# A change to a kernel

A Trainium2 kernel in raw Bass. Each change is traced through the code before it is run; then its result is given, and at the end why.

## The inputs

From the reference program:

~~~python
D_MODEL = 2048
BATCH = 1
SEQ = 512
DEPTH = 1
DEC_BATCH = 1
DEC_SEQ = 32
PAST_LEN = 512
CHUNK = 64
MIX_WIDTH = D_MODEL
A_DK = 64
A_DV = 2 * A_DK
A_HEADS = (MIX_WIDTH // 2) // A_DV
B_DH = 64
B_HEADS = (MIX_WIDTH // 2) // B_DH
B_KV_HEADS = B_HEADS // 4
B_GROUP = B_HEADS // B_KV_HEADS
WINDOW = 128
WINDOW_CHUNKS = WINDOW // CHUNK
D_FF = ((11 * D_MODEL // 4) + 127) // 128 * 128
CONV_W = 3
Q_BLOCK = 128
EPS = 1e-6
NEG = -1e30
A_QW = A_HEADS * 2 * A_DK
A_KW = A_HEADS * 2 * A_DK
A_VW = A_HEADS * A_DV
B_QW = B_HEADS * B_DH
B_KW = B_KV_HEADS * B_DH
B_VW = B_KV_HEADS * B_DH
IN_WIDTH = A_QW + A_KW + A_VW + B_QW + B_KW + B_VW
IN_SPLITS = [A_QW, A_QW + A_KW, A_QW + A_KW + A_VW, A_QW + A_KW + A_VW + B_QW,
             A_QW + A_KW + A_VW + B_QW + B_KW]
kernel_name = 'hybrid_diffattn_sinkswa_convffn_stream'
~~~

The reference program's inputs, by name, type and shape:

~~~text
x_prompt: float32 [1, 512, 2048]
x_sample: float32 [1, 32, 2048]
cache_a_k: float32 [1, 1, 512, 8, 128]
cache_a_v: float32 [1, 1, 512, 8, 128]
cache_b_k: float32 [1, 1, 128, 4, 64]
cache_b_v: float32 [1, 1, 128, 4, 64]
state_conv: float32 [1, 1, 2, 11264]
c_prompt: float32 [1, 2048]
c_sample: float32 [1, 2048]
w_mod: float32 [1, 2048, 12288]
b_mod: float32 [1, 12288]
g_attn: float32 [1, 2048]
w_in: float32 [1, 2048, 4608]
lambda_q1: float32 [1, 64]
lambda_k1: float32 [1, 64]
lambda_q2: float32 [1, 64]
lambda_k2: float32 [1, 64]
subln_g: float32 [1, 128]
sinks: float32 [1, 16]
w_out: float32 [1, 2048, 2048]
g_ffn: float32 [1, 2048]
w_up: float32 [1, 2048, 11264]
conv_w: float32 [1, 3, 11264]
conv_b: float32 [1, 11264]
w_down: float32 [1, 5632, 2048]
g_final: float32 [2048]
~~~

## The kernel

This version passes the check below. Parts that the changes do not touch are left out, as marked.

~~~python
from contextlib import ExitStack
import concourse.bass as bass
from concourse import mybir
F32 = mybir.dt.float32
F32R = mybir.dt.float32r
ALU = mybir.AluOpType
ACT = mybir.ActivationFunctionType
P = 128
D = 2048
KT = D // P
TP, TS = 512, 32
T = TP + TS
QT = TP // P
H0 = T // 2
HALF = [(0, H0), (H0, T - H0)]
PIECES = [[(0, H0, 0)], [(H0, TP - H0, 0), (TP, TS, 1)]]
BLK = 8
CW = BLK * P
NR = 4
NW = 4
PAST = 512
CHUNK = 64
A_HEADS, A_DK, A_DV = 8, 64, 128
# ... lines 24 to 26 left out
DFF = 5632
FT = DFF // P
GRP = 4
# ... lines 30 to 33 left out
LOWEST = -3.0e38
ZSLABS = 36
ZH = 2 * ZSLABS
OH = 2 * KT
# ... lines 38 to 44 stand in the diff
EG = 512
EGT = EG // P
E_GROUPS = MOD_EARLY // EGT
EK = CW // EG
EPG = KT // EK
EC = E_GROUPS * EPG
# ... lines 51 to 62 left out
TURNS = [(h, i) for h in range(A_HEADS) for i in range(6)]
# ... lines 64 to 72 left out
    for u, first in ((0, 54), (1, 56), (2, 58), (4, 66), (5, 68), (6, 70)):
# ... lines 74 to 80 left out
    for hf in range(ZH):
# ... lines 82 to 106 left out
def pv_blocks(t):
# ... lines 108 to 116 left out
    first = (P, 0, 0, [(129 * e, P, "new", 0, 64 * e, 64, 64 * e, P * e) for e in range(2)])
# ... lines 118 to 123 left out
for _k, (_hf, _p, _n, _t, _x) in enumerate(SLOTS):
# ... lines 125 to 135 left out
def next_ahead(k):
    t = SLOTS[k + 1][3] if k + 1 < len(SLOTS) else None
    return t if t is not None and scored_ahead(t) else None
def prev_out(k, back):
    t = SLOTS[k - back][3] if k >= back else None
    return t if t is not None and has_out(t) else None
X_AT = 8
# ... lines 143 to 153 stand in the diff
    c = [n for n, h in enumerate(LATE_AT) if h == hf]
    if parts == 1:
        return c[:1], c[1:]
    return (c[:1] if part == 0 else c[1:] if part == 1 else []), []
def early_tile(g):
    return (SC_A if g % 2 else SH_A) + EGT * (g // 2)
STREAM = [("e", _e) for _e in range(EC)] + [("w", 0), ("w", 1)]
for _hf in range(ZH + OH):
    _late = [("mod", _n) for _n, _h in enumerate(LATE_AT) if _h == _hf]
    STREAM += _late[:1]
# ... lines 164 to 184 stand in the diff
def build(nc, A, O):
    w_in, w_out, w_mod = A["w_in"][0], A["w_out"][0], A["w_mod"][0]
    w_up, w_down = A["w_up"][0], A["w_down"][0]
    scratch = nc.dram_tensor("x_transposed", (KT, P, T), F32, kind="Internal").ap()
    ctx = ExitStack()
    with ctx:
        def on(stack, name, shape, dt=F32):
            return stack.enter_context(nc.sbuf_tensor(name, shape, dt))
        def sem(name):
            return ctx.enter_context(nc.semaphore(name))
        w_raw = [on(ctx, f"w_raw{i}", [P, CW]) for i in range(NR)]
        w_hi = [on(ctx, f"w_hi{i}", [P, CW], F32R) for i in range(NW)]
        w_lo = [on(ctx, f"w_lo{i}", [P, CW], F32R) for i in range(NW)]
        cols = on(ctx, "cols", [P, 9, P])
        mod = on(ctx, "mod", [P, MOD_TILES, 2])
        cs = on(ctx, "cs", [P, KT, 2])
        ident = on(ctx, "ident", [P, P])
        ones = on(ctx, "ones", [P, P])
# ... lines 203 to 206 left out
        CT, BT, GT, CONV_W, CONV_B, STATE = 0, 1, 2, 3, 6, 7
# ... lines 208 to 232 left out
        past_kT = on(st1, "past_kT", [P, 4 * P])
        scores = [on(st1, f"scores{i}", [P, 1024]) for i in range(2)]
        probsT = on(st1, "probsT", [P, 512])
        o_raw = on(st1, "o_raw", [P, P])
# ... lines 237 to 245 stand in the diff
        gsub = on(st1, "gsub", [P, P])
        st1.close()
        st2 = ExitStack()
        x1 = on(st2, "x1", [P, KT, T])
        st3 = st2
        ext = [on(st3, f"ext{i}", [P, TP + 2 * (TS + 2)]) for i in range(2)]
        cv = [on(st3, f"cv{i}", [P, T + 2]) for i in range(2)]
        n2_st = ExitStack()
        n2_sq, n2_acc, n2_rstd = [on(n2_st, f"n2_{x}", [P, T]) for x in ("sq", "acc", "rstd")]
        n2_st.close()
        y_hi = [on(st3, "y_hi0", [P, GRP, T], F32R)]
        y_lo = [on(st3, "y_lo0", [P, GRP, T], F32R)]
# ... lines 258 to 265 stand in the diff
        h2_t, h2_h = (lambda i, b=b: b[i % 2][:, H0 * (i // 2 % 2):H0 * (i // 2 % 2) + H0] for b in (cv, ext))
        f_sq, f_sum = cv, ext[1][:, 0:T]
        ps = ctx.enter_context(nc.psum_tensor("ps", [P, 8, 512], F32))
        psw = ps[:, :, :].rearrange("p b n -> p (b n)")
        def bank(b, n=1):
            return psw[:, 512 * b:512 * (b + n)]
        G = [bank(0), bank(1)]
        S = [bank(2, 2), bank(4, 2)]
        def out_bank(hf):
            return bank(hf % (2 if hf < ZH else 4))
# ... lines 276 to 280 left out
        ld_raw = [sem(f"ld_raw{i}") for i in range(NR)]
# ... lines 282 to 284 left out
        m_used, m_late, mod_ok = sem("m_used"), sem("m_late"), sem("mod_ok")
        late_d, late_act, late_p, n_aff2 = sem("late_d"), sem("late_act"), sem("late_p"), sem("n_aff2")
        n_mul, n_aff, n_hi, x_ok = sem("n_mul"), sem("n_aff"), sem("n_hi"), sem("x_ok")
        act_own, dve_own, pool_own = sem("act_own"), sem("dve_own"), sem("pool_own")
        s_hi, s_lo = sem("s_hi"), sem("s_lo")
# ... lines 290 to 298 left out
        u_done, u_ev, c_gate, c_val, c_silu, y_mul, y_hi_ok, y_ok = (
            sem(x) for x in ("u_done", "u_ev", "c_gate", "c_val", "c_silu", "y_mul", "y_hi_ok", "y_ok"))
        d_done, d_ev = sem("d_done"), sem("d_ev")
# ... lines 302 to 319 left out
        def _(sp):
            def slot_free(old):
                if old[0] != "mod":
                    sp.wait_ge(s_lo, old[1] + 1 + (EC if old[0] == "w" else 0))
                else:
                    sp.wait_ge(late_d, LK * (old[1] + 1))
                    sp.wait_ge(late_act, old[1] + 1)
            for r, x in enumerate(STREAM):
                slot = r % NR
                q = (r - X_AT - NR - 5) // 4
                if r % 4 == 1 and 0 <= q < 4:
                    sp.wait_ge(xt_ev, 4 * q + 4)
# ... lines 332 to 335 left out
                dst = w_raw[slot][:, :].rearrange("p (k n) -> p k n", n=P)
                if x[0] == "e":
                    c0, r0 = P * early_tile(x[1] // EPG), EK * P * (x[1] % EPG)
                    sp.dma_start(w_raw[slot][:, :].rearrange("p (k n) -> p k n", n=EG),
                                 w_mod[r0:r0 + EK * P, c0:c0 + EG].rearrange("(k p) n -> p k n", p=P)
                                 ).then_inc(ld_raw[slot], 16)
                elif x[0] == "mod":
                    c0, r0 = P * MOD_EARLY + LG * (x[1] // LPG), LK * P * (x[1] % LPG)
                    sp.dma_start(w_raw[slot][:, :].rearrange("p (k n) -> p k n", n=LG),
                                 w_mod[r0:r0 + LK * P, c0:c0 + LG].rearrange("(k p) n -> p k n", p=P)
                                 ).then_inc(ld_raw[slot], 16)
                elif x[1] < ZH:
                    s, half = x[1] // 2, x[1] % 2
                    at = 0
                    for c0, n in w_in_cols(s):
                        src = w_in[1024 * half:1024 * half + 1024, c0:c0 + n]
# ... lines 352 to 357 stand in the diff
                        sp.dma_start(dst, w_out[0:1024, P * n:P * n + P].rearrange("(k p) n -> p k n", p=P)
                                     ).then_inc(ld_raw[slot], 16)
                    else:
                        for u in range(2):
                            for m in range(2):
                                r0 = 1024 + 512 * m + 256 * u
                                src = w_out[r0:r0 + 256, P * n:P * n + P]
                                sp.dma_start(dst[64 * u:64 * u + 64, 4 * m:4 * m + 4, :],
                                             src.rearrange("(i p) n -> p i n", p=64)
# ... lines 367 to 376 stand in the diff
            def down(c, nth, g, n0_):
                slot = c % NR
                sp.wait_ge(s_lo, nth - NR + 1)
# ... lines 380 to 388 stand in the diff
                        up(6 * jj + n, i * 24 + (SC0 + 16 + 6 * jj + n), (i + 1) * GRP + jj, n % 2, DFF * (n // 2))
                    for n in range(2):
                        down(6 * jj + 4 + n, i * 24 + (SC0 + 16 + 6 * jj + 4 + n), i, 4 * jj + 2 * n)
            for n in range(8):
                down(n, SC0 + 16 + 24 * (NG - 1) + n, NG - 1, 2 * n)
            for t, ready, n in ((0, f_scd, 1), (2, f_sca, 1), (1, f_scd, 2), (3, f_sca, 2)):
                sp.wait_ge(ready, n)
                sp.dma_start(O["y_p"][0, P * t:P * t + P, :], y_nat[:, t, :]).then_inc(store, 16)
            sp.wait_ge(f_scd, 3)
            sp.dma_start(O["y_s"][0], y_nat[0:TS, QT, :]).then_inc(store, 16)
            sp.wait_ge(store, 16 * (QT + 1))
        @block.gpsimd
        def _(pool):
# ... lines 402 to 406 left out
            pool.memset(ones[:, :], 1.0).then_inc(consts, 1)
# ... lines 408 to 413 left out
            pool.tensor_tensor(pair[0:4, :], ident[0:4, 0:2], ident[0:4, 2:4], ALU.add).then_inc(consts, 1)
            tiled = lambda a: a.rearrange("(k p) -> k p", p=P)
            pool.dma_start(rows[0:MOD_TILES, BT, :], tiled(A["b_mod"][0])).then_inc(ld_rows, 16)
# ... lines 417 to 428 left out
            for kt in range(KT):
# ... lines 430 to 432 left out
                pool.tensor_tensor(n0_sq[kt % 2][:, :], xT[:, kt, :], xT[:, kt, :], ALU.mult).then_inc(sq_mul, 1)
# ... lines 434 to 442 left out
            for kt in range(KT):
                pool.tensor_tensor(xT[:, kt, :], xT[:, kt, :], n0_rstd[:, :], ALU.mult).then_inc(n_mul, 1)
# ... lines 445 to 448 left out
            def natural(ki, item):
# ... lines 450 to 453 left out
                if item == "s":
                    lo = 0 if ki < A_HEADS else P - TS
                    for x, b, sm in (("v", v_nat[ki % 2], st_v), ("k", k_nat, st_k)):
                        if ki < A_HEADS:
                            dst = O[f"a{x}_s"][0, 0, :, ki, :]
                        else:
                            m = ki - A_HEADS
                            dst = O[f"b{x}_s"][0, 0, lo:, 2 * m:2 * m + 2, :].rearrange("t h d -> t (h d)")
                        pool.dma_start(dst, b[0:TS, 4 * P:5 * P]).then_inc(sm, 16)
                elif ki < A_HEADS:
                    dst = O[f"a{item}_p"][0, 0, :, ki, :].rearrange("(t p) d -> p t d", p=P)
                    pool.dma_start(dst, buf[:, 0:512].rearrange("p (t d) -> p t d", d=P)).then_inc(sem_, 16)
                else:
                    m = ki - A_HEADS
                    dst = O[f"b{item}_p"][0, 0, :, 2 * m:2 * m + 2, :].rearrange("t h d -> t (h d)")
                    pool.dma_start(dst, buf[:, 384:512]).then_inc(sem_, 16)
# ... lines 470 to 513 left out
            def late_add(n):
                g, p = n // LPG, n % LPG
                if p == 0 and g >= 2:
                    pool.wait_ge(m_late, LGT * (g - 1))
# ... lines 518 to 528 stand in the diff
            table(0)
            next_table, next_pk, next_pv = 1, 1, 1
            for k, (hf, part, parts, t, item) in enumerate(SLOTS):
                pt = prev_out(k, 1)
# ... lines 533 to 556 left out
            pool.wait_ge(t_score, len(TURNS))
# ... lines 558 to 565 left out
            for n in range(LATE1, LATE1 + LATE2):
                late_add(n)
            for kt in range(KT):
                i = KT + kt
                pool.wait_ge(n_mul, KT + i + 1)
# ... lines 571 to 576 stand in the diff
                    pool.tensor_tensor(f_sum, f_sq[0][:, 0:T], f_sq[1][:, 0:T], ALU.add).then_inc(f_add, 1)
                elif kt > 1:
                    pool.wait_ge(f_add, kt - 1)
                    pool.tensor_tensor(f_sum, f_sum, f_sq[kt % 2][:, 0:T], ALU.add).then_inc(f_add, 1)
            pool.wait_ge(uc_ev, 1)
            for r in range(4):
                dst = O["conv_p" if r < 2 else "conv_s"][0, 0, r % 2, :].rearrange("(j p) -> j p", p=P)
                pool.dma_start(dst, u_rows[0:2 * FT, r, :]).then_inc(st_conv, 16)
# ... lines 585 to 587 left out
        def _(act):
# ... lines 589 to 600 left out
            act.activation(cs[:, :, :].rearrange("p k g -> p g k"),
                           cols[:, CT, 0:2 * KT].rearrange("p (g k) -> p g k", g=2), ACT.Silu).then_inc(cs_ok, 1)
# ... lines 603 to 605 left out
            def root(n, dst):
                act.wait_ge(ss_ok, n + 1)
                act.activation(dst, bank(4 if n else 0, 2)[:, 0:T], ACT.Sqrt, bias=eps, scale=1.0 / D).then_inc(sd_ok, 1)
            def hi(c, raw, count):
                act.wait_ge(ld_raw[raw], count)
                act.activation(w_hi[c % NW][:, :], w_raw[raw][:, :], ACT.Copy).then_inc(s_hi, 1)
            def hi_early(c):
                if c >= NW:
                    act.wait_ge(g_done, 2 * ((c - NW) // 2) + 2)
                else:
                    act.wait_ge(m_used, EC - NW + c + 1)
                hi(c, RAW_OF[("w", c)] % NR, LOADED[("w", c)])
            def group_out(g):
# ... lines 619 to 621 left out
                act.activation(mod_rows[g % 2][0:4, :], bank(7 - g % 2)[0:4, :], ACT.Copy).then_inc(e_ev, 1)
# ... lines 623 to 635 left out
            for e in range(EC):
# ... lines 637 to 642 left out
                if 0 <= kt < KT:
                    act.wait_ge(xt_t, kt + 1)
                    act.activation(xT[:, kt, :], bank(2 * (kt % 2), 2)[:, 0:T], ACT.Copy).then_inc(xt_ev, 1)
# ... lines 646 to 648 left out
                if e == SUM_AT + LAG:
                    root(0, n0_rstd[:, :])
                if e in NORM_AT:
                    h_hi(NORM_AT[e])
# ... lines 653 to 665 stand in the diff
                act.wait_ge(t_ttr, t + 1)
                st = stats[:, t % 4, :]
                for np_, _pc, sc, n, _tc, _e, _q, _k, i in segments(t):
                    n += 0 if is_a(t) else 1
# ... lines 670 to 681 left out
            for k, (hf, part, parts, t, item) in enumerate(SLOTS):
                pt, pp = prev_out(k, 1), prev_out(k, 2)
                if t is not None and scored_ahead(t):
                    softmax_exp(t)
                if pt is not None and is_a(pt):
                    act.wait_ge(b6_done, USE6[("p", pt)])
                    if pv_blocks(pt)[0][0] == P:
                        n = P * len(pv_blocks(pt)[0][3])
                        act.activation(probsT[:, 0:n], B6[:, 0:n], ACT.Copy).then_inc(b6_free, 1)
                    else:
                        act.activation(probsT[:, 0:P], B6[:, 0:P], ACT.Copy)
# ... lines 693 to 699 stand in the diff
                                             B7[:, 256 + c:256 + c + n], ACT.Copy)
                    ins.then_inc(t_otev, 1)
                if t is not None and not scored_ahead(t):
                    softmax_exp(t)
                if hf is not None and part == 0 and hf + 2 < FC0:
# ... lines 705 to 708 left out
                if hf is None:
                    for kt in TAIL_SPLITS[k - TAIL]:
                        act.wait_ge(g_done, ZH)
                        act.wait_ge(t_otev, len(OUTS) if kt == KT - 1 else OUT_COUNT[4 * (kt - 8) + 51] if kt >= 8
                                    else OUT_COUNT[6 * kt + 5])
                        act.activation(x_hi[:, kt, :], oT[:, kt, :], ACT.Copy).then_inc(n_hi, 1)
                if pt is not None:
                    act.wait_ge(t_pv, OUT_COUNT[pt])
                    act.wait_ge(t_comb, OUT_COUNT[pt])
                    st = stats[:, pt % 4, :]
                    if is_a(pt):
# ... lines 720 to 722 left out
                        act.activation(square[0:n, :], B7[0:n, 0:P], ACT.Square, scale=inv,
                                       accum_out=st[0:n, 17:18]).then_inc(t_o, 1)
# ... lines 725 to 731 left out
                if item:
# ... lines 733 to 746 left out
                    else:
                        c0 = 0 if ki < A_HEADS else 3 * P
                        act.activation(k_nat[:, c0:512], B6[:, c0:512], ACT.Copy).then_inc(b6_free, 1)
                for n in end:
                    late_mul(n)
            for hf in range(ZH, ZH + OH):
                if hf + 2 < FC0:
                    hi_early(hf + 2)
                for x in late_of(hf, 0, 1):
                    for n in x:
# ... lines 757 to 763 stand in the diff
            hi_ffn((1, None))
            act.wait_ge(g_done, ZH + OH)
            hi_ffn((2, None))
            hi_ffn((3, None))
            root(1, n2_rstd[:, :])
            def h2_affine(i):
                kt, src, dst = i % KT, h2_t(i), h2_h(i)
# ... lines 771 to 774 left out
                act.activation(dst[:, 0:c], src[:, 0:c], ACT.Identity, bias=mod[:, SH_F + kt, 0:1],
                               scale=mod[:, SC_F + kt, 0:1]).then_inc(h2_ok, 1)
# ... lines 777 to 788 left out
            def u_copy(x, h, count):
                act.wait_ge(u_done, count)
                for a, n, g in PIECES[h]:
                    ins = act.activation(ext[x][:, a + 2 + 2 * g:a + 2 + 2 * g + n],
                                         bank(2 * x + h)[:, a - HALF[h][0]:a - HALF[h][0] + n], ACT.Copy)
                ins.then_inc(u_ev, 1)
            def hidden(J, par, jj, f, has_down):
                at = lambda n: (f[0] + n, f[1])
# ... lines 797 to 807 stand in the diff
                    act.wait_ge(c_val, J)
                u_copy(1, 0, J * 4 + (2 if first else 3))
                u_copy(1, 1, J * 4 + 4)
                if has_down:
                    hi_ffn(at(6))
                    hi_ffn(at(7))
                act.wait_ge(c_gate, J + 1)
                act.activation(cv[0][:, :], cv[0][:, :], ACT.Silu).then_inc(c_silu, 1)
                act.wait_ge(y_mul, J + 1)
                for a, n, g in ((0, TP, 0), (TP, TS, 1)):
                    ins = act.activation(y_hi[par][:, jj, a:a + n], cv[1][:, a + 2 * g:a + 2 * g + n], ACT.Copy)
# ... lines 819 to 824 stand in the diff
                        hidden(i * (2 * GRP) + (GRP * (gg + 1) + jj), (gg + 1) % 2, jj,
                               (4 * GRP + 24 * gg + 6 * jj, i), True)
            def squares(kts):
                for kt in kts:
                    act.wait_ge(d_ev, 4 + 8 * GRP * (NG - 1) + 2 * kt + 2)
# ... lines 830 to 865 left out
        def _(dve):
# ... lines 867 to 871 left out
            def row_out(i):
                n = ROW_COUNTS[i]
                dve.wait_ge(rows_t, i + 1)
                dve.tensor_copy(cols[:, i, 0:n], psw[:, 2048 + P * i:2048 + P * i + n]).then_inc(rows_ev, 1)
# ... lines 876 to 912 left out
            def lo(c, raw, nth):
                dve.wait_ge(s_hi, nth + 1)
                dve.tensor_tensor(w_lo[c % NW][:, :], w_raw[raw][:, :], w_hi[c % NW][:, :].bitcast(F32), ALU.subtract
                                  ).then_inc(s_lo, 1)
# ... lines 917 to 961 left out
            lo(0, RAW_OF[("w", 0)] % NR, EC)
            lo(1, RAW_OF[("w", 1)] % NR, EC + 1)
            group_mod(E_GROUPS - 1)
            for kt in range(len(NORM_AT), KT):
# ... lines 966 to 978 stand in the diff
                dve.wait_ge(ld_raw[RAW_OF[x] % NR], LOADED[x])
                if n % LPG == 0 and g >= 2:
                    dve.wait_ge(m_late, LGT * (g - 1))
                if n == LATE1:
                    dve.wait_ge(x_ok, 2 * KT)
                for k in range(LK):
# ... lines 985 to 994 stand in the diff
                dve.wait_ge(g_done, hf + 1)
                x, i = SLABS[hf // 2]
                buf = zq[i % 2] if x == "q" else zk[i % 2] if x == "k" else zv
                a, n = HALF[hf % 2]
                ins = dve.tensor_scalar(buf[:, a:a + n], G[hf % 2][:, 0:n], SCALE if x == "q" else 1.0, None, ALU.mult)
                (late_out(hf) or ins).then_inc(g_free, 1)
            def softmax_max(t):
# ... lines 1002 to 1006 left out
                st, sb, segs = stats[:, t % 4, :], scores[t % 2], segments(t)
# ... lines 1008 to 1011 left out
                for np_, pc, sc, n, tc, e, _q, _k, c in segs:
                    first = LOWEST if is_a(t) else sinks[0:np_, head(e):head(e) + 1]
# ... lines 1014 to 1022 left out
            def combine(t):
                qi, i = TURNS[t]
                dve.wait_ge(t_exp, t + 1)
                st = stats[:, t % 4, :]
# ... lines 1027 to 1044 left out
            for k, (hf, part, parts, t, item) in enumerate(SLOTS):
# ... lines 1046 to 1048 left out
                if hf == 5:
                    dve.wait_ge(ld_sub, 16)
                    dve.tensor_scalar(gsub[:, :], gsub[:, :], 1.0 - LAMBDA_INIT, None, ALU.mult).then_inc(small_ok, 1)
# ... lines 1052 to 1079 left out
                if pt is not None and is_a(pt):
                    dve.wait_ge(t_rstd, OUT_A[pt])
                    n = pv_blocks(pt)[0][0]
                    dve.scalar_tensor_tensor(out=o_norm[0:n, 0:P], in0=o_raw[0:n, :], scalar=stats[0:n, pt % 4, 19:20],
                                             in1=gsub[0:n, :], op0=ALU.mult, op1=ALU.mult).then_inc(t_on_a, 1)
# ... lines 1085 to 1092 left out
            for hf in range(ZH, ZH + OH):
# ... lines 1094 to 1101 left out
                for x in late_of(hf, 0, 1):
                    for c in x:
                        late_sum(c)
                if h:
                    dve.wait_ge(g_free, hf + 1)
                    add_square(n, x1, n2_sq[:, :], n2_acc[:, :])
            dve.wait_ge(g_free, ZH + OH)
# ... lines 1109 to 1114 stand in the diff
            inverse(1, n2_rstd[:, :])
            dve.wait_ge(mod_ok, KT // EGT + 1)
            normalise()
            dve.wait_ge(x_ok, 4 * KT)
            for x in range(2):
                ins = dve.memset(ext[x][:, 0:2], 0.0)
            ins.then_inc(d_ev, 4)
            def conv(x, J, done):
                tile = J + FT * x
                dve.tensor_copy(ext[x][:, TP + 2:TP + 4], cols[:, STATE:STATE + 2, bass.ds(tile, 1)]
                                .rearrange("p a b -> p (a b)")).then_inc(ext_ok, 1)
                dve.wait_ge(ext_ok, J * 2 + (x + 1))
                dve.tensor_copy(u_last[:, bass.ds(tile, 1), :].rearrange("p o (a b) -> p (o a) b", b=2),
                                ext[x][:, TP:TP + 2 * (TS + 2)].rearrange("p (a b) -> p a b", b=TS + 2)[:, :, 0:2])
                w = lambda i: cols[:, CONV_W + i, bass.ds(tile, 1)]
                dve.tensor_scalar(cv[x][:, :], ext[x][:, 2:T + 4], w(2), cols[:, CONV_B, bass.ds(tile, 1)],
                                  ALU.mult, ALU.add).then_inc(cv_ok, 1)
                dve.wait_ge(cv_ok, J * 4 + (2 * x + 1))
                dve.scalar_tensor_tensor(out=cv[x][:, :], in0=ext[x][:, 1:T + 3], scalar=w(1), in1=cv[x][:, :],
                                         op0=ALU.mult, op1=ALU.add).then_inc(cv_ok, 1)
                dve.wait_ge(cv_ok, J * 4 + (2 * x + 2))
                dve.scalar_tensor_tensor(out=cv[x][:, :], in0=ext[x][:, 0:T + 2], scalar=w(0), in1=cv[x][:, :],
                                         op0=ALU.mult, op1=ALU.add).then_inc(done, 1)
            def down_out(q, jj, Jd):
                dve.wait_ge(d_done, Jd * 8 + (q + 1))
# ... lines 1140 to 1150 stand in the diff
                conv(1, J, c_val)
                out = (lambda q: down_out(q, jj, J - GRP)) if has_down else (lambda q: None)
                out(0)
                dve.wait_ge(c_val, J + 1)
                dve.wait_ge(c_silu, J + 1)
                dve.tensor_tensor(cv[1][:, :], cv[0][:, :], cv[1][:, :], ALU.mult).then_inc(y_mul, 1)
# ... lines 1157 to 1162 left out
                dve.wait_ge(y_hi_ok, J + 1)
                for a, n, g in ((0, TP, 0), (TP, TS, 1)):
                    ins = dve.tensor_tensor(y_lo[par][:, jj, a:a + n], cv[1][:, a + 2 * g:a + 2 * g + n],
                                            y_hi[par][:, jj, a:a + n].bitcast(F32), ALU.subtract)
                ins.then_inc(y_ok, 1)
                for q in range(4, 8):
# ... lines 1169 to 1174 stand in the diff
                        hidden(i * (2 * GRP) + (GRP * (gg + 1) + jj), (gg + 1) % 2, jj,
                               (4 * GRP + 24 * gg + 6 * jj, i), True)
            lo_ffn((LAST_DOWN + 2, None))
            lo_ffn((LAST_DOWN + 3, None))
            for n in range(8):
                for q in range(4 * (n % 2), 4 * (n % 2) + 4):
                    down_out(q, n // 2, GRP * (NG - 1) + n // 2)
                for kt in (2 * n, 2 * n + 1):
                    dve.wait_ge(d_ev, 4 + 8 * GRP * (NG - 1) + 2 * kt + 2)
                    if kt >= 2:
                        dve.wait_ge(f_t, kt - 1)
                    dve.tensor_scalar(xg[kt % 2][:, :], x1[:, kt, :], cols[:, GT, 2 * KT + kt:2 * KT + kt + 1], None,
                                      ALU.mult).then_inc(f_mul, 1)
# ... lines 1188 to 1199 left out
        def _(pe):
# ... lines 1201 to 1206 left out
            def sum_squares(n, acc):
# ... lines 1208 to 1210 left out
                pe.matmul(bank(b + 1)[:, 0:TS], ones[:, :], acc[:, TP:T], start=True, stop=True).then_inc(ss_ok, 1)
            def group_columns(g):
# ... lines 1213 to 1215 left out
                for t in range(EGT):
                    col = 2 * (early_tile(g) + t)
                    mm = pe.matmul(bank(5)[:, col:col + 2], mod_rows[g % 2][0:4, P * t:P * t + P], pair[0:4, :],
                                   start=True, stop=True)
                mm.then_inc(e_t, 1)
            pe.wait_ge(c_lo, 1)
            for e in range(EC):
                g, first = e // EPG, e % EPG == 0
# ... lines 1224 to 1227 left out
                pe.wait_ge(s_lo, e + 1)
                for k in range(EK):
                    kt = EK * (e % EPG) + k
                    for part in (w_hi, w_lo):
                        mm = pe.matmul(bank(7 - g % 2)[0:4, :], c_parts[:, kt, :], part[e % NW][:, EG * k:EG * k + EG],
                                       start=(kt == 0 and part is w_hi), stop=(kt == KT - 1 and part is w_lo))
                mm.then_inc(m_used, 1)
# ... lines 1235 to 1251 left out
                if e % EPG == LAG and e >= EPG:
                    group_columns(g - 1)
            group_columns(E_GROUPS - 1)
            def products(out, n, hi_w, lo_w, hi_x, lo_x, first, last):
# ... lines 1256 to 1268 stand in the diff
                for kt in kts:
                    c = 2 * s + kt // BLK
                    if kt == 0:
                        if hf >= 2:
                            pe.wait_ge(g_free, hf - 1 if hf < ZH + 2 else max(hf - 3, ZH))
# ... lines 1274 to 1280 stand in the diff
                        pe.wait_ge(x_ok, (KT if hf else 0) + kt + 1)
                    w = slice(P * (kt % BLK), P * (kt % BLK) + P)
                    mm = products(out_bank(hf), n, w_hi[c % NW][:, w], w_lo[c % NW][:, w], x_hi[:, kt, a:a + n],
                                  x_lo[:, kt, a:a + n], kt == 0, kt == KT - 1)
                    if kt == KT - 1:
                        mm.then_inc(g_done, 1)
            def z_ready(ki_or_qi, what):
                pe.wait_ge(g_free, 2 * SLAB_OF[(what, ki_or_qi)] + 2)
            def score(t):
# ... lines 1290 to 1295 left out
                for np_, pc, _sc, _n, _tc, e, q0, keys, _c in segments(t):
                    r = slice(64 * e, 64 * e + 64)
                    for src, k0, n in keys:
# ... lines 1299 to 1301 left out
                        mm = pe.matmul(S[t % 2][0:np_, pc:pc + n], zq[qi % 2][r, q0:q0 + np_], kk,
                                       start=True, stop=True)
                        pc += n
                mm.then_inc(t_score, 1)
# ... lines 1306 to 1308 left out
            def turn_probs(t):
# ... lines 1310 to 1314 left out
                for np_, _c, _tok, blocks in pv_blocks(t):
                    for sc, n, _src, _tile, _vc, _vn, _oc, tc in blocks:
                        mm = pe.transpose(B6[0:n, tc:tc + np_], scores[t % 2][0:np_, sc:sc + n], ident[0:np_, 0:np_])
                mm.then_inc(b6_done, 1)
            def values(t):
                ki = kv_of(TURNS[t][0])
                pe.wait_ge(b6_free, max(USE6[("p", t)], USE6[("x", ki, "s" if TURNS[t][1] >= 3 else "v")]))
# ... lines 1322 to 1324 left out
                for np_, _c, tok, blocks in pv_blocks(t):
                    if tok == TP:
                        pe.wait_ge(ld_pv, 16 * (ki + 1))
                    for j, (_sc, n, src, tile, vc, vn, oc, tc) in enumerate(blocks):
                        v = (past_v if src == "past" else v_nat[ki % 2])[0:n, P * tile + vc:P * tile + vc + vn]
                        first = j == 0 or blocks[j - 1][6] != oc
                        last = j == len(blocks) - 1 or blocks[j + 1][6] != oc
                        mm = pe.matmul(B7[0:np_, oc:oc + vn], probsT[0:n, tc:tc + np_], v, start=first, stop=last)
                mm.then_inc(t_pv, 1)
            def turn_output(t):
# ... lines 1335 to 1338 left out
                for np_, c, _tok, _b in pv_blocks(t):
                    mm = pe.transpose(B7[:, 256 + c:256 + c + np_], o_norm[0:np_, c:c + P], ident[0:np_, 0:np_])
                mm.then_inc(t_ot, 1)
            def kv_item(ki, x):
                z_ready(ki, "v" if x in "vs" else "k")
                bank6(USE6[("x", ki, x)])
                if x == "v":
                    for t in range(QT):
                        mm = pe.transpose(B6[:, P * t:P * t + P], zv[:, P * t:P * t + P], ident[:, :])
                elif x == "s":
                    pe.transpose(B6[0:TS, 0:P], zv[:, TP:T], ident[:, :])
                    mm = pe.transpose(B6[0:TS, P:2 * P], zk[ki % 2][:, TP:T], ident[:, :])
                elif x == "p":
                    pe.wait_ge(ld_pk, 16 * (ki + 1))
                    for t in range(4 if ki < A_HEADS else 1):
                        mm = pe.transpose(B6[:, P * t:P * t + P], past_k[:, P * t:P * t + P], ident[:, :])
                else:
                    for t in range(0 if ki < A_HEADS else 3, QT):
                        mm = pe.transpose(B6[:, P * t:P * t + P], zk[ki % 2][:, P * t:P * t + P], ident[:, :])
                mm.then_inc(b6_done, 1)
            for k, (hf, part, parts, t, item) in enumerate(SLOTS):
                pt, pp = prev_out(k, 1), prev_out(k, 2)
# ... lines 1361 to 1388 left out
            pe.wait_ge(g_free, ZH + OH)
            def lo_ready(f):
                n, i = f
                pe.wait_ge(s_lo, SC0 + n + 1 if i is None else i * LOOP_CHUNKS + (SC0 + n + 1))
            def up(J, f, x, halves=(0, 1)):
                for h in halves:
# ... lines 1395 to 1400 stand in the diff
                            lo_ready((c, f[1]))
                        if isinstance(J, int) and J == 0 and x == 0:
                            pe.wait_ge(x_ok, 2 * KT + KT * h + kt + 1)
                        w = slice(P * (kt % BLK), P * (kt % BLK) + P)
                        mm = products(bank(2 * x + h), n, w_hi[c % NW][:, w], w_lo[c % NW][:, w], x_hi[:, kt, a:a + n],
                                      x_lo[:, kt, a:a + n], kt == 0, kt == KT - 1)
                    mm.then_inc(u_done, 1)
            def down(Jd, f, par, halves=range(8)):
                for q in halves:
# ... lines 1410 to 1412 left out
                    pe.wait_ge(d_ev, Jd * 8 + (q + 1))
                    a, n = HALF[h]
                    for kt in range(GRP):
                        w = slice(256 * kt + P * nn, 256 * kt + P * nn + P)
                        mm = products(bank(4 + q % 4), n, w_hi[c % NW][:, w], w_lo[c % NW][:, w], y_hi[par][:, kt, a:a + n],
                                      y_lo[par][:, kt, a:a + n], kt == 0, kt == GRP - 1)
                    mm.then_inc(d_done, 1)
            for h in range(2):
                up(0, (0, None), 0, (h,))
                up(0, (0, None), 1, (h,))
            for jj in range(1, GRP):
                up(jj, (4 * jj, None), 0)
                up(jj, (4 * jj, None), 1)
            with pe.Fori(0, (NG - 1) // 2) as i:
                for gg in range(2):
                    for jj in range(GRP):
                        J = i * (2 * GRP) + (GRP * (gg + 1) + jj)
                        f = (4 * GRP + 24 * gg + 6 * jj, i)
                        up(J, f, 0)
                        up(J, f, 1)
                        if jj == 0:
                            pe.wait_ge(y_ok, J)
# ... lines 1435 to 1454 left out
            for t in range(QT + 1):
                n = P if t < QT else TS
                mm = pe.matmul(bank(0)[0:n, t:t + 1], f_sum[:, P * t:P * t + n], ones[:, 0:1], start=True, stop=True)
            mm.then_inc(f_sum_t, 1)
            pe.wait_ge(c_val, FT)
            for r in range(4):
                mm = pe.transpose(bank(3)[0:2 * FT, P * r:P * r + P], u_last[:, :, r], ident[:, :])
            mm.then_inc(uc_t, 1)
# ... lines 1463 to 1470 left out
def kernel(**inputs):
# ... lines 1472 to 1476 left out
    for name in _INS:
        a = np.ascontiguousarray(inputs[name])
        arrays[f"in_{name}"] = a
        A[name] = nc.dram_tensor(f"in_{name}", a.shape, mybir.dt.from_np(a.dtype), kind="ExternalInput").ap()
    for name, shape in _OUTS:
        O[name] = nc.dram_tensor(f"out_{name}", shape, F32, kind="ExternalOutput").ap()
# ... lines 1483 to 1485 left out
~~~

## The check

Each version is built for the chip and then run in the instruction-level simulator with its race detector on. The run must end, and the outputs must be finite and agree with the reference within bounds. A version can fail by a data race, a semaphore race, a deadlock, NaN or inf, wrong values, a read of memory that it has not written, or a refusal by the build. The simulator fills memory that was never written with NaN and refuses most reads of bytes that still belong to an earlier tile. The race detector takes semaphore waits and drains, with what follows from them, as order. Queue order serves between TensorE's matmuls and transposes, except in the row-tile case below; on another engine it does not order a compute instruction's write after an earlier compute instruction's read, whatever the distance. It also counts as data races, when nothing orders them, two engines on one PSUM bank and 32-partition quadrant, reads included; two matmuls from different row tiles of one tiling mode into one bank and quadrant; and two Pool instructions in which different Q7 cores both read or both write the same 16 partitions, the cores being counted from each operand's start partition. A wait on an engine's compute instruction covers its earlier compute instructions. Most reads of SBUF or PSUM bytes last written under another tensor's name are refused, padding included.

## Change 1, to the kernel above

~~~diff
--- before.py
+++ after.py
@@ -38,7 +38,7 @@
 MOD_EARLY = 32
 MOD_TILES = 96
 SH_A, SC_A, GT_A, SH_F, SC_F, GT_F = range(0, MOD_TILES, KT)
-LG = 256
+LG = 512
 LGT = LG // P
 LK = CW // LG
 LPG = KT // LK
@@ -143,11 +143,14 @@
 SUM_AT = X_AT + KT + 2
 LAG = NW
 NORM_AT = {34 + 2 * k if k < 8 else 57 + 2 * (k - 8): k for k in range(12)}
-LATE1 = 24 * LPG
-LATE2 = (MOD_TILES - MOD_EARLY) // LGT * LPG - LATE1
-LATE_AT = [3 + n * 60 // LATE1 for n in range(LATE1)] + [ZH + 1 + n * 28 // LATE2 for n in range(LATE2)]
-SUM_OF = {LATE_AT[LPG * g + LPG - 1] + 2 + t: (g, t) for g in range((LATE1 + LATE2) // LPG) for t in range(LGT)}
-assert len(SUM_OF) == (LATE1 + LATE2) // LPG * LGT and max(SUM_OF) < ZH + OH
+LATE1 = 10 * LPG
+LATE2 = 4 * LPG
+LATE3 = 2 * LPG
+LSUM = 2
+LATE_AT = [2 + n * 48 // LATE1 for n in range(LATE1)] + [ZH + 1 + n * 28 // LATE2 for n in range(LATE2)]
+SUM_OF = {LATE_AT[LPG * g + LPG - 1] + 2 + t: (g, LSUM * t)
+          for g in range((LATE1 + LATE2) // LPG) for t in range(LGT // LSUM)}
+assert len(SUM_OF) == (LATE1 + LATE2) // LPG * LGT // LSUM and max(SUM_OF) < ZH + OH
 def late_of(hf, part, parts):
     if hf is None:
         return [], []
@@ -164,21 +167,34 @@
     if _hf + 2 < ZH + OH:
         STREAM.append(("w", _hf + 2))
     STREAM += _late[1:]
+FC0 = ZH + OH
+HEAD = 4 * GRP
+HEAD_LATE = {}
+for _j in range(GRP):
+    for _q in range(2):
+        HEAD_LATE[_j, _q] = [LATE1 + LATE2 + 4 * _j + 2 * _q + _i for _i in range(2)]
+STREAM += [("w", FC0 + _n) for _n in range(4)]
+for _j in range(GRP):
+    for _q in range(2):
+        if _j:
+            STREAM.append(("w", FC0 + 4 * _j + 2 + _q))
+        STREAM += [("mod", _n) for _n in HEAD_LATE[_j, _q]]
+    if _j + 1 < GRP:
+        STREAM += [("w", FC0 + 4 * _j + 4), ("w", FC0 + 4 * _j + 5)]
 RAW_OF = {x: r for r, x in enumerate(STREAM)}
 def chunk_dmas(c):
     if c < ZH:
         x, qi = SLABS[c // 2]
         return 2 if x == "q" and qi >= A_HEADS else 1
-    return 4 if c % 2 else 1
+    return 4 if c < FC0 and c % 2 else 1
 LOADED = {}
 _count = [0] * NR
 for _r, _x in enumerate(STREAM):
     _count[_r % NR] += 16 * (chunk_dmas(_x[1]) if _x[0] == "w" else 1)
     LOADED[_x] = _count[_r % NR]
 FFN_RAW = list(_count)
-FC0 = ZH + OH
 SC0 = EC + FC0
-assert len(STREAM) % NR == FC0 % NR == EC % NR == 0
+assert len(STREAM) % NR == FC0 % NR == EC % NR == HEAD % NR == 0
 LOOP_CHUNKS = 2 * GRP * 6
 LAST_DOWN = 4 * GRP + LOOP_CHUNKS * (NG - 1) // 2
 ROW_COUNTS = [2 * KT, MOD_TILES, 3 * KT] + [2 * FT] * 6
@@ -237,9 +253,6 @@
         o_norm = on(st1, "o_norm", [P, 2 * P])
         square = on(st1, "square", [P, P])
         oT = on(st1, "oT", [P, KT, T])
-        late = oT[:, KT - 4:KT, :].rearrange("p k n -> p (k n)")
-        acc_d, acc_p = ([late[:, LG * (2 * x + i):LG * (2 * x + i) + LG] for i in range(2)] for x in range(2))
-        late_prod = late[:, 4 * LG:4 * LG + CW]
         tab_a = on(st1, "tab_a", [P, TAB])
         tab_b = on(st1, "tab_b", [P, 256])
         tab = [on(st1, f"tab{i}", [P, TAB]) for i in range(2)]
@@ -258,8 +271,20 @@
         fin_st = ExitStack()
         xg = [on(fin_st, f"xg{i}", [P, T]) for i in range(2)]
         fin_st.close()
+        late_st = ExitStack()
+        late_f = on(late_st, "late_f", [P, 4096])
+        late_st.close()
         y_hi.append(on(st3, "y_hi1", [P, GRP, T], F32R))
         y_lo.append(on(st3, "y_lo1", [P, GRP, T], F32R))
+        late_z = oT[:, KT - 8:KT, :].rearrange("p k n -> p (k n)")
+        def late_at(n, first, size):
+            return (late_z if n < LATE1 else late_f)[:, first:first + size]
+        def acc_d(g):
+            return late_at(LPG * g, LG * (g % 2), LG)
+        def acc_p(g):
+            return late_at(LPG * g, LG * (2 + g % 2), LG)
+        def late_prod(n, k):
+            return late_at(n, 2048 + CW * (n % 2) + LG * k, LG)
         u_last = on(st3, "u_last", [P, 2 * FT, 4])
         u_rows = on(st3, "u_rows", [P, 4, P])
         st3.close()
@@ -352,6 +377,11 @@
                         sp.dma_start(dst[:, :, at:at + n], src.rearrange("(k p) n -> p k n", p=P)
                                      ).then_inc(ld_raw[slot], 16)
                         at += n
+                elif x[1] >= FC0:
+                    n = x[1] - FC0
+                    c0, r0 = DFF * (n % 4 // 2) + P * (n // 4), 1024 * (n % 2)
+                    sp.dma_start(dst, w_up[r0:r0 + 1024, c0:c0 + P].rearrange("(k p) n -> p k n", p=P)
+                                 ).then_inc(ld_raw[slot], 16)
                 else:
                     n, half = (x[1] - ZH) // 2, x[1] % 2
                     if half == 0:
@@ -367,10 +397,7 @@
                                              ).then_inc(ld_raw[slot], 16)
             def up(c, nth, j, k, base):
                 slot = c % NR
-                if isinstance(nth, int) and nth - SC0 < NR:
-                    slot_free(STREAM[nth - SC0 - NR])
-                else:
-                    sp.wait_ge(s_lo, nth - NR + 1)
+                sp.wait_ge(s_lo, nth - NR + 1)
                 sp.dma_start(w_raw[slot][:, :].rearrange("p (k n) -> p k n", n=P),
                              w_up[1024 * k:1024 * k + 1024, bass.ds(base + P * j, P)]
                              .rearrange("(k p) n -> p k n", p=P)).then_inc(ld_raw[slot], 16)
@@ -380,9 +407,8 @@
                 sp.dma_start(w_raw[slot][:, :].rearrange("p (k n) -> p k n", n=256),
                              w_down[bass.ds(g * (GRP * P), GRP * P), P * n0_:P * n0_ + 256]
                              .rearrange("(k p) n -> p k n", p=P)).then_inc(ld_raw[slot], 16)
-            for j in range(GRP):
-                for n in range(4):
-                    up(4 * j + n, SC0 + 4 * j + n, j, n % 2, DFF * (n // 2))
+            for x in STREAM[-NR:]:
+                slot_free(x)
             with sp.Fori(0, NG - 1) as i:
                 for jj in range(GRP):
                     for n in range(4):
@@ -518,11 +544,12 @@
                 if n == LATE1:
                     pool.wait_ge(x_ok, 2 * KT)
                 pool.wait_ge(late_act, n + 1)
-                acc, prod = acc_p[g % 2], lambda k: late_prod[:, LG * k:LG * k + LG]
+                acc = acc_p(g)
                 if n:
                     pool.wait_ge(late_p, n)
                 for k in range(1 if p == 0 else 0, LK):
-                    ins = pool.tensor_tensor(acc, prod(0) if p == 0 and k == 1 else acc, prod(k), ALU.add)
+                    ins = pool.tensor_tensor(acc, late_prod(n, 0) if p == 0 and k == 1 else acc, late_prod(n, k),
+                                             ALU.add)
                     if k < LK - 1:
                         step(ins)
                 ins.then_inc(late_p, 1)
@@ -571,6 +598,8 @@
                 pool.wait_ge(x_ok, 2 * KT + i - 3)
                 pool.tensor_scalar(h2_h(i)[:, TP - H0:T - H0], h2_t(i)[:, TP - H0:T - H0], mod[:, SC_F + kt, 1:2],
                                    mod[:, SH_F + kt, 1:2], ALU.mult, ALU.add).then_inc(h2_sample, 1)
+            for n in range(LATE1 + LATE2, LATE1 + LATE2 + LATE3):
+                late_add(n)
             for kt in range(KT):
                 pool.wait_ge(f_square, kt + 1)
                 if kt == 1:
@@ -653,13 +682,13 @@
             def late_mul(n):
                 x = ("mod", n)
                 act.wait_ge(ld_raw[RAW_OF[x] % NR], LOADED[x])
-                if n:
-                    act.wait_ge(late_p, n)
+                if n >= 2:
+                    act.wait_ge(late_p, n - 1)
                 if n == LATE1:
                     act.wait_ge(x_ok, 2 * KT)
                 for k in range(LK):
                     kt = LK * (n % LPG) + k
-                    ins = act.activation(late_prod[:, LG * k:LG * k + LG], w_raw[RAW_OF[x] % NR][:, LG * k:LG * k + LG],
+                    ins = act.activation(late_prod(n, k), w_raw[RAW_OF[x] % NR][:, LG * k:LG * k + LG],
                                          ACT.Copy, scale=cs[:, kt, 1:2])
                 ins.then_inc(late_act, 1)
             def softmax_exp(t):
@@ -693,7 +722,7 @@
                         act.activation(probsT[0:TS, P:P + TS], B6[0:TS, P:P + TS], ACT.Copy).then_inc(b6_free, 1)
                 if pp is not None:
                     act.wait_ge(t_ot, OUT_COUNT[pp])
-                    if TURNS[pp][0] >= KT - 4:
+                    if TURNS[pp][0] >= KT - 8:
                         act.wait_ge(m_late, LATE1 // LPG * LGT)
                     for n, c, tok, _b in pv_blocks(pp):
                         ins = act.activation(oT[:, TURNS[pp][0], tok:tok + n],
@@ -757,7 +786,10 @@
                         late_mul(n)
             def hi_ffn(f):
                 n, i = f
-                count = FFN_RAW[n % NR] + 16 * (n // NR + 1)
+                if n < HEAD and i is None:
+                    hi(n, RAW_OF[("w", FC0 + n)] % NR, LOADED[("w", FC0 + n)])
+                    return
+                count = FFN_RAW[n % NR] + 16 * ((n - HEAD) // NR + 1)
                 hi(n, n % NR, count if i is None else i * (LOOP_CHUNKS // NR * 16) + count)
             act.wait_ge(g_done, ZH + OH - 2)
             hi_ffn((0, None))
@@ -797,11 +829,17 @@
                 first = isinstance(J, int) and J == 0
                 act.wait_ge(u_done, J * 4 + 1)
                 if not first:
-                    hi_ffn(at(2))
-                    hi_ffn(at(3))
+                    for q in range(2):
+                        hi_ffn(at(2 + q))
+                        if not has_down:
+                            for n in HEAD_LATE[jj, q]:
+                                late_mul(n)
                     act.wait_ge(c_gate, J)
                 u_copy(0, 0, J * 4 + 1)
                 u_copy(0, 1, J * 4 + (3 if first else 2))
+                if first:
+                    for n in HEAD_LATE[0, 0] + HEAD_LATE[0, 1]:
+                        late_mul(n)
                 hi_ffn(at(4))
                 hi_ffn(at(5))
                 if not first:
@@ -819,6 +857,7 @@
                 ins.then_inc(y_hi_ok, 1)
             for jj in range(GRP):
                 hidden(jj, 0, jj, (4 * jj, None), False)
+            act.wait_ge(m_late, (LATE1 + LATE2 + LATE3) // LPG * LGT)
             with act.Fori(0, (NG - 1) // 2) as i:
                 for gg in range(2):
                     for jj in range(GRP):
@@ -966,13 +1005,16 @@
                 h_lo(kt)
             def lo_early(c):
                 lo(c, RAW_OF[("w", c)] % NR, EC + c)
+            def late_cols(tile, n, b):
+                for st in range(2):
+                    ins = dve.tensor_tensor(mod[:, tile:tile + n, st], b[:, H0 + st:H0 + 2 * n:2],
+                                            cols[:, BT, tile:tile + n], ALU.add)
+                return ins
             def late_out(hf):
                 if hf not in SUM_OF:
                     return None
                 g, t = SUM_OF[hf]
-                tile = MOD_EARLY + LGT * g + t
-                return dve.tensor_scalar(mod[:, tile, :], out_bank(hf)[:, H0:H0 + 2], cols[:, BT, tile:tile + 1], None,
-                                         ALU.add)
+                return late_cols(MOD_EARLY + LGT * g + t, LSUM, out_bank(hf))
             def late_sum(n):
                 x = ("mod", n)
                 g = n // LPG
@@ -985,10 +1027,10 @@
                     kt = LK * (n % LPG) + k
                     w, c = w_raw[RAW_OF[x] % NR][:, LG * k:LG * k + LG], cs[:, kt, 0:1]
                     if kt == 0:
-                        ins = dve.tensor_scalar(acc_d[g % 2], w, c, None, ALU.mult)
+                        ins = dve.tensor_scalar(acc_d(g), w, c, None, ALU.mult)
                     else:
                         dve.wait_ge(late_d, KT * g + kt)
-                        ins = dve.scalar_tensor_tensor(out=acc_d[g % 2], in0=w, scalar=c, in1=acc_d[g % 2],
+                        ins = dve.scalar_tensor_tensor(out=acc_d(g), in0=w, scalar=c, in1=acc_d(g),
                                                        op0=ALU.mult, op1=ALU.add)
                     ins.then_inc(late_d, 1)
             def z_out(hf):
@@ -1109,6 +1151,9 @@
             scales(SC_F, KT, KT)
             def lo_ffn(f):
                 n, i = f
+                if n < HEAD and i is None:
+                    lo(n, RAW_OF[("w", FC0 + n)] % NR, SC0 + n)
+                    return
                 lo(n, n % NR, SC0 + n if i is None else i * LOOP_CHUNKS + (SC0 + n))
             for n in range(4):
                 lo_ffn((n, None))
@@ -1140,11 +1185,18 @@
                 gated(4 * jj + q // 2, q % 2, bank(4 + q % 4), GT_F).then_inc(d_ev, 1)
             def hidden(J, par, jj, f, has_down):
                 at = lambda n: (f[0] + n, f[1])
-                if not isinstance(J, int) or J:
-                    lo_ffn(at(2))
-                    lo_ffn(at(3))
+                first = isinstance(J, int) and J == 0
+                if not first:
+                    for q in range(2):
+                        lo_ffn(at(2 + q))
+                        if not has_down:
+                            for n in HEAD_LATE[jj, q]:
+                                late_sum(n)
                 dve.wait_ge(u_ev, J * 4 + 2)
                 conv(0, J, c_gate)
+                if first:
+                    for n in HEAD_LATE[0, 0] + HEAD_LATE[0, 1]:
+                        late_sum(n)
                 lo_ffn(at(4))
                 lo_ffn(at(5))
                 dve.wait_ge(u_ev, J * 4 + 4)
@@ -1169,6 +1221,9 @@
                     out(q)
             for jj in range(GRP):
                 hidden(jj, 0, jj, (4 * jj, None), False)
+            for g in range((LATE1 + LATE2) // LPG, (LATE1 + LATE2 + LATE3) // LPG):
+                dve.wait_ge(m_late, LGT * (g + 1))
+                late_cols(MOD_EARLY + LGT * g, LGT, bank(3 * (g % 2)))
             with dve.Fori(0, (NG - 1) // 2) as i:
                 for gg in range(2):
                     for jj in range(GRP):
@@ -1256,13 +1311,15 @@
                 pe.matmul(out[:, 0:n], hi_w, hi_x, start=first, stop=False)
                 pe.matmul(out[:, 0:n], hi_w, lo_x, start=False, stop=False)
                 return pe.matmul(out[:, 0:n], lo_w, hi_x, start=False, stop=last)
-            def late_tile(g, t, hf):
+            def late_tile(g, t, n, b):
                 pe.wait_ge(late_d, KT * (g + 1))
                 pe.wait_ge(late_p, LPG * (g + 1))
-                for st, acc in enumerate((acc_d, acc_p)):
-                    mm = pe.matmul(out_bank(hf)[:, H0 + st:H0 + st + 1], acc[g % 2][:, P * t:P * t + P], ones[:, 0:1],
-                                   start=True, stop=True)
-                mm.then_inc(m_late, 1)
+                for i in range(n):
+                    for st, acc in enumerate((acc_d(g), acc_p(g))):
+                        c = H0 + 2 * i + st
+                        mm = pe.matmul(b[:, c:c + 1], acc[:, P * (t + i):P * (t + i) + P], ones[:, 0:1],
+                                       start=True, stop=True)
+                mm.then_inc(m_late, n)
             def tiles(hf, kts):
                 s, h = hf // 2, hf % 2
                 a, n = HALF[h]
@@ -1274,7 +1331,7 @@
                         if hf == ZH + 2:
                             pe.wait_ge(t_ttr, len(TURNS))
                         if hf in SUM_OF:
-                            late_tile(*SUM_OF[hf], hf)
+                            late_tile(*SUM_OF[hf], LSUM, out_bank(hf))
                     if kt % BLK == 0 and h == 0:
                         pe.wait_ge(s_lo, EC + c + 1)
                     if hf in (0, ZH):
@@ -1395,6 +1452,8 @@
                     a, n = HALF[h]
                     if not isinstance(J, int) or J:
                         pe.wait_ge(u_ev, J * 4 + (2 * x + h - 3))
+                    if isinstance(J, int) and J == GRP - 1 and x == h:
+                        late_tile((LATE1 + LATE2) // LPG + x, 0, LGT, bank(2 * x + h))
                     for kt in range(KT):
                         c = f[0] + 2 * x + kt // BLK
                         if kt % BLK == 0 and h == 0:
~~~

### Trace

1. The diff, in its order.
 - Constants: LG 256→512, so LGT=4, LK=2, LPG=8. LATE1=80, LATE2=32, LATE3=16, LSUM=2; `LATE_AT` and `SUM_OF` are rebuilt.
 - At its end `STREAM` gains 16 w_up chunks and 16 mod chunks; `chunk_dmas`, FC0 and HEAD follow.
 - Buffers: `late_z` is oT heads 8..15; `late_f` is 16 KiB under y_hi1/y_lo1. acc_d, acc_p and late_prod become functions, with two product buffers.
 - SP: head w_up loads come through STREAM, and `slot_free` runs on its last four entries.
 - Pool: `late_add` uses the new buffers; a second late loop covers n=112..127.
 - ACT: `late_mul` waits late_p n-1; the oT guard moves to head 8; `hi_ffn` has a head case; `hidden` gains late_mul; m_late is awaited before Fori.
 - DVE: `late_cols`, the head case of `lo_ffn`, late_sum in `hidden`, and reads of banks 0 and 3 after the head.
 - PE: `late_tile` takes n tiles and a bank; `up` calls it at J=3.

2. Schedule counts. Groups number 128/8=16, times 4 tiles = 64 = 96-32. EC = 8*8 = 64. For n<80, `LATE_AT` runs 2..49. Group 0 ends at n=7, hf 6, with sums at hf 8 and 9. Group 9 ends at hf 49, with sums at 51 and 52. Group 10 ends at 79 (81, 82), and group 13 at 100 (102, 103). SUM_OF has 28 keys, as 112/8*4/2 requires, and max 103 < 104. Both parts of the assert hold. STREAM is 64+104+112+16+16 = 312, divisible by 4.

3. Buffers. acc_d covers columns 0..1023, acc_p 1024..2047, and products 2048+1024*(n%2)+512k end at 4096. `late_z` has 8*544=4352 columns and `late_f` 4096. Both fit. y_hi1+y_lo1 take 17408 bytes per partition, above late_f's 16384, so the stack does not grow there.

4. Is a product buffer overwritten too early? late_mul(n) writes buffer n%2, last read by late_add(n-2), which raises late_p to n-1. `act.wait_ge(late_p, n - 1)` is exactly that. The acc reuse, `m_late, LGT * (g - 1)`, for g=2 wants 4, which is group 0's four tiles (two increments of 2). Closed.

5. Does the oT guard at head 8 deadlock? It wants m_late ≥ 40, given by hf 52. The 36 slabs at two halves each put eight A heads (q, k, v) in 48 halves if the order is per head; SLABS is left out. On that order the first B turn needs the halves through 53, after hf 52. The order is not printed, so this stays likely, not proven. A heads write oT 0..7, disjoint from late_z.

6. Does the earlier start at hf 2 meet stage-0 readers under oT? hf 0 waits x_ok through 16, so g_done ≥ 1 follows every first-phase x_ok. `hi_early(4)` waits g_done ≥ 2 at hf 2. Its place relative to late_mul(0), and the layout beneath oT, are in lines left out. Nothing printed shows a fault.

7. late_f at n=80 (hf 73). ACT, DVE and Pool each have `wait_ge(x_ok, 2 * KT)` at n == LATE1, after all oT copies and hence all turns' outputs. At the far end, ACT's `m_late` ≥ 64 precedes the first par=1 write of y_hi1, and `late_tile` had waited late_d and late_p for all its groups. DVE waits the same count before y_lo1. Closed, apart from the unprinted identity of the st1 tensors underneath.

8. Head stream order. SP issues w0..w3, m112..115, w4, w5, w6, m116, m117, w7, m118, m119, and so on. ACT and DVE at J=0 take late 112..115 before hi/lo 4 and 5; J=1 takes chunk 6, 116, 117, chunk 7, 118, 119. They agree. The last four entries are m125, w15, m126, m127; `slot_free` covers all four slots before the loop loads chunk 16 into slot 0.

9. Can PE wait forever at J=3? `late_tile(14...)` wants late_d 240 and late_p 120, from n ≤ 119, done during J=1. Group 15 needs n ≤ 127; ACT gets there after `u_done` ≥ 13, given by x=0, h=0 of J=3, which PE has issued by then. Pool's second late loop needs m_late 56 at most, from groups 0..13. No cycle.

10. PSUM placement. At J=3, x=h=0 writes group 14 into `bank(0)` columns 272..279; x=h=1 writes group 15 into `bank(3)`. The up products use columns 0..271. The start=True of the following product clears bits but not data, as the Trainium skill's PSUM page states, so the values survive on the bank.

11. Who protects the read of those columns? DVE, after all of hidden(3), executes `dve.wait_ge(m_late, LGT * (g + 1))` then `late_cols(..., bank(3 * (g % 2)))`: group 14 reads bank 0, group 15 reads bank 3. These instructions have no then_inc. The question is what holds PE off bank 0 until then.

12. PE's next writer of bank 0 is `up(J, f, 0)` at J=4, h=0, the first thing in its Fori. Its waits are:
 - `u_ev, J * 4 + (2 * x + h - 3)` = 16-3 = 13, met by ACT's first copy of J=3;
 - `lo_ready((c, f[1]))` for chunks 16 and 17.
 The x_ok branch needs an int J equal to 0, and `pe.wait_ge(y_ok, J)` stands after both ups.

13. Chunks 16 and 17 are `lo_ffn(at(4))` and `lo_ffn(at(5))` of DVE's hidden(3) (f[0]=12). They come before `wait_ge(u_ev, J * 4 + 4)`, conv(1), the y_mul and the y_lo writes, all ahead of `late_cols`. Their hi halves come in ACT's hidden(3), which also waits for nothing after late_cols. So PE may write bank 0 for J=4 while DVE is still in conv(1) or reading columns 272..279.

14. Could the read be ordered the other way? DVE waits m_late 60, incremented by late_tile(14) at J=3, which precedes PE's J=4 products. The J=4 products have no wait on the DVE read, and DVE does not wait for them either. Disjoint columns do not help: the Trainium skill's PSUM page says two engines on one bank and quadrant collide whatever the address, and both use all 128 partitions. This pair is unordered.

15. Bank 3 for comparison: J=4, x=1 needs chunks 18 and 19, whose `lo_ffn(at(2))` and `lo_ffn(at(3))` follow late_cols on DVE. A wait on those covers the read, so bank 3 is ordered; only bank 0 is exposed.

16. The remaining DVE read-after-write on mod (tiles 88..95) is covered by the cv_ok self waits in conv at J=4 before the first `gated`. Operand legality in late_cols holds: one PSUM input, one SBUF input, fp32 throughout.

17. Weighing: the certain fault is the unordered pair on bank 0, DVE's late_cols for group 14 against PE's matmuls of J=4, h=0. After u_ev reaches 16, PE is free to start J=4 while DVE has conv(1) and the gating still to do, so the overlap is likely in time as well as unsynchronised. Slab order and unprinted tensors are lesser doubts. The forecast is a data race through a PSUM bank conflict.

Verdict before the run: it fails with a data race (chance of passing: 5 in 100).

### Result

The version failed with a data race.

~~~text
PsumBankConflict: PSUM bank conflict (core 0): DVE READ(ps) and the earlier PE WRITE(ps) both use PSUM bank 0, partitions 0-31, and nothing orders them: the earlier instruction is PE instruction #7245 and engine DVE is only synchronized with PE instructions through #7197.
Prior Instruction I-18132 :  PE Matmult out=[dt.float32@ps_set:[[4096, 128], [1, 272]]] in=[dt.float32r@x_hi_set+8160:[[8704, 128], [1, 272]], dt.float32r@w_lo1_set+896:[[1024, 128], [1, 128]]] start_tensor_calc=False stop_tensor_calc=True tile_size=(128, 128) tile_position=(0, 0)  update:S[u_done]++1
Current Instruction I-8084 : DVE TensorTensor wait:S[m_late]>=60 out=[dt.float32@mod_set+176:[[192, 128], [2, 4]]] in=[dt.float32@ps_set+272:[[4096, 128], [2, 4]], dt.float32@cols_set+216:[[1152, 128], [1, 4]]] op=AluOpType.add 
~~~

## Trying a fix

Steps 12 to 14 found this fault. The message's `DVE TensorTensor` waiting for `m_late` 60 is group 14's `late_cols` on bank 0; PE instruction #7245 is a 272-column `up` product there, past #7197, DVE's last synchronised point. Step 15's order for bank 3 must be supplied to group 14.

~~~diff
--- before.py
+++ after.py
@@ -1224,5 +1224,5 @@
             for g in range((LATE1 + LATE2) // LPG, (LATE1 + LATE2 + LATE3) // LPG):
                 dve.wait_ge(m_late, LGT * (g + 1))
-                late_cols(MOD_EARLY + LGT * g, LGT, bank(3 * (g % 2)))
+                late_cols(MOD_EARLY + LGT * g, LGT, bank(2 + g % 2))
             with dve.Fori(0, (NG - 1) // 2) as i:
                 for gg in range(2):
@@ -1453,6 +1453,6 @@
                     if not isinstance(J, int) or J:
                         pe.wait_ge(u_ev, J * 4 + (2 * x + h - 3))
-                    if isinstance(J, int) and J == GRP - 1 and x == h:
-                        late_tile((LATE1 + LATE2) // LPG + x, 0, LGT, bank(2 * x + h))
+                    if isinstance(J, int) and J == GRP - 1 and x == 1:
+                        late_tile((LATE1 + LATE2) // LPG + h, 0, LGT, bank(2 * x + h))
                     for kt in range(KT):
                         c = f[0] + 2 * x + kt // BLK
~~~

Groups 14 and 15 now use banks 2 and 3 at x=1. At J=4 both are written only after chunk 18's `s_lo`, which DVE raises after both reads. DVE's `u_ev` 16 closes the J=3 products and ACT copies. Before the sums, `u_ev` 11 and 12 release the banks. `late_d` 240 and 256 stay reachable, and `m_late` still ends at 64. The main risk is a hidden fault in unprinted buffers or schedule lines. Chance of passing: 80 in 100.

The patched version passed the check.

The run confirms that moving groups 14 and 15 to banks 2 and 3 at `x == 1` passes the check; it was not run on a chip. The patch cures the fault: no wait is added, and the `s_lo` wait on chunk 18, which PE already had, now orders both banks after both reads. It gives up the earlier place of group 14's sums, which now follow the `x=0` products of J=3.

## Why change 1 failed

The rule is in the check: two engines on one PSUM bank and quadrant need an order between them, even at disjoint columns and for a read. The Trainium skill's PSUM page says such a collision raises an error and corrupts reads, so a chip would be exposed too (not run).

In the kernel before the change, `z_out` put the `g_free` increment on the `late_out` instruction itself, and PE's later tiles wait on `g_free`.

The trace in hindsight. Steps 11 to 14 decided it. Step 15 rightly cleared bank 3, and the run bears out that chunk 18's order serves bank 2 as well. One loose phrase: step 17's "After u_ev reaches 16, PE is free"; the wait is for 13, as step 12 had it, plus the lo halves of chunks 16 and 17. Step 5's slab order, step 6's overlay, step 7's st1 tensors and step 16's `gated` rest on left-out lines. The patched version keeps the buffers and the guard at `KT - 8`, so its simulator run closes the doubts of steps 5 to 7 there; none was raised as a fault.

To carry over. When a change parks results in unused columns of a PSUM bank, find the accesses to that bank and quadrant by other engines, reads included, and check that each is ordered against the parked read. For a later access, it is enough that a wait depends on an increment on the parked read itself or on a later compute instruction of the engine that reads.
